# A change to a kernel

A Trainium2 kernel in Tile. Each change is traced through the code before it is run; then its result is given, and at the end why.

## The inputs

From the reference program:

~~~python
D_MODEL = 2048
BATCH = 1
SEQ = 128
DEPTH = 1
DEC_BATCH = 1
DEC_SEQ = 512
PAST_LEN = 128
GRID_W = 64
N_HEADS = 8
QK_NOPE_DIM = 128
ROPE_DIM = 64
V_DIM = 128
KV_RANK = 256
ATTN_W = N_HEADS * V_DIM
CONV_W = D_MODEL - ATTN_W
CONV_K = 3
Q_COLS = N_HEADS * (QK_NOPE_DIM + ROPE_DIM)
IN_COLS = Q_COLS + KV_RANK + ROPE_DIM + 3 * CONV_W
D_FF = -(-8 * D_MODEL // (3 * 256)) * 256
Q_BLOCK = 128
ROPE_THETA = 10000.0
EPS = 1e-6
kernel_name = "hybrid_mla_shortconv_diffusion_step"
_drawn_inputs = setup_inputs
def setup_inputs(seed: int = 0) -> dict:
    key = jax.random.key(seed)
    ks = jax.random.split(key, 24)
    f32 = jnp.float32
    def nrm(k, shape, s=1.0):
        return jax.random.normal(k, shape, f32) * s
    def gain(k, shape):
        return 1.0 + 0.05 * jax.random.normal(k, shape, f32)
    return {
        'x_prompt': nrm(ks[0], (BATCH, SEQ, D_MODEL)),
        'x_sample': nrm(ks[1], (DEC_BATCH, DEC_SEQ, D_MODEL)),
        'cache_ckv': nrm(ks[2], (DEC_BATCH, DEPTH, PAST_LEN, KV_RANK)),
        'cache_krope': nrm(ks[3], (DEC_BATCH, DEPTH, PAST_LEN, ROPE_DIM)),
        'c': nrm(ks[4], (DEC_BATCH, D_MODEL)),
        'c_ctx': nrm(ks[5], (D_MODEL,)),
        'w_ada': nrm(ks[6], (DEPTH, D_MODEL, 6 * D_MODEL), 0.5 * D_MODEL ** -0.5),
        'b_ada': nrm(ks[7], (DEPTH, 6 * D_MODEL), 0.02),
        'g_norm1': gain(ks[8], (DEPTH, D_MODEL)),
        'w_in': nrm(ks[9], (DEPTH, D_MODEL, IN_COLS), D_MODEL ** -0.5),
        'g_kv': gain(ks[10], (DEPTH, KV_RANK)),
        'w_uk': nrm(ks[11], (DEPTH, KV_RANK, N_HEADS, QK_NOPE_DIM), KV_RANK ** -0.5),
        'w_uv': nrm(ks[12], (DEPTH, KV_RANK, N_HEADS, V_DIM), KV_RANK ** -0.5),
        'w_conv': nrm(ks[13], (DEPTH, CONV_K, CONV_W), CONV_K ** -0.5),
        'g_attn_out': gain(ks[14], (DEPTH, ATTN_W)),
        'g_conv_out': gain(ks[15], (DEPTH, CONV_W)),
        'w_out': nrm(ks[16], (DEPTH, D_MODEL, D_MODEL), D_MODEL ** -0.5),
        'g_norm2': gain(ks[17], (DEPTH, D_MODEL)),
        'w_gate_up': nrm(ks[18], (DEPTH, D_MODEL, 2 * D_FF), D_MODEL ** -0.5),
        'w_down': nrm(ks[19], (DEPTH, D_FF, D_MODEL), D_FF ** -0.5),
        'g_final': gain(ks[20], (D_MODEL,)),
    }
def setup_inputs(seed=0):
    import zlib
    import numpy as np
    out = dict(_drawn_inputs(seed))
    spreads = {}
    factors = {'cache_krope': 3.351, 'g_attn_out': 5.654, 'g_conv_out': 5.62, 'g_norm2': 4.099}
    for name, (base, spread) in spreads.items():
        noise = np.random.default_rng([zlib.crc32(name.encode()), seed]).standard_normal(out[name].shape)
        drawn = base * np.exp(spread * noise) if base else spread * noise
        out[name] = __import__('jax').numpy.asarray(drawn.astype(out[name].dtype))
    for name, factor in factors.items():
        out[name] = (out[name] * factor).astype(out[name].dtype)
    return out
~~~

## The kernel

This version passes the check below.

~~~python
from contextlib import ExitStack
import numpy as np
import concourse.bacc as bacc
import concourse.bass as bass
import concourse.tile as tile
from concourse import mybir
from concourse.bass_utils import run_bass_kernel_spmd
F32 = mybir.dt.float32
F32R = mybir.dt.float32r
AF = mybir.ActivationFunctionType
ALU = mybir.AluOpType
AX = mybir.AxisListType
P = 128
D = 2048
KT = D // P
NH = 8
NOPE = 128
ROPE = 64
KVR = 256
CW = 1024
DFF = 5632
NMID = DFF // P
CHUNK = 4
NU = KT // 4
ND_U = (NMID - CHUNK) // 4
WINDOW = KT // 2
JOINS = (0, 1, 2, 3, 8, 9, 10, 11, 16, 17)
S = 512
C = 128
QK = NOPE + ROPE
SCALE = QK ** -0.5
EPS = 1e-6
GRID_W = 64
NR = 57
FIRST = dict(acc=2, aw=2, wr=3, wh=3, wl=3, T1=4, T2=3)
SECOND = dict(wr=3, ws=1, hl=3, T1=4, T2=3)
NEARLY = 8
GROUPS = [(0,), (1,)] + [(k, k + 1) for k in range(2, KT, 2)]
RATES = (0.82, 1.1, 0.83)
PRODUCTS = (("p1", 0, "b11", 322), ("p2", 1, "b21", 322), ("p6", 5, "t2", 322), ("p7", 3, "t3", 322),
            ("p4", 2, "t4", 322), ("p5", 4, "n1", 320), ("p3", 6, "b22", 320))
LAG = 1
_OFF = {}
def _columns(*names):
    n = 0
    for name, w in names:
        _OFF[name] = (n, n + w)
        n += w
    return n
NFIRST = _columns(("bada1", 2 * 32), ("g1", 2 * KT), ("gkv", 2), ("ctx", 2 * P), ("ctxkr", P), ("sel", 4))
NCONST = _columns(("bada2", 2 * 64), ("g2", 2 * KT), ("gattn", 8), ("gconv", 8), ("gfin", KT), ("wconv", 24), ("ident", P))
def build(nc, a):
    with tile.TileContext(nc, schedule_with_timeline_sim=True) as tc, ExitStack() as es:
        pool = es.enter_context(tc.tile_pool(name="sb", bufs=1))
        dram = es.enter_context(tc.tile_pool(name="dr", bufs=1, space=bass.MemoryType.DRAM))
        _emit(nc, tc, pool, dram, a)
def _emit(nc, tc, pool, dram, a):
    V, A, T, G = nc.vector, nc.scalar, nc.tensor, nc.gpsimd
    brief_pools, psums = ExitStack(), ExitStack()
    bpool, bufs = brief_pools.enter_context(tc.tile_pool(name="first", bufs=1, reuse_waits="tile")), FIRST
    psum = psums.enter_context(tc.tile_pool(name="ps", bufs=1, space=bass.MemoryType.PSUM, reuse_waits="tile"))
    def R(dtype=F32, shape=(P, 2, 320), name="r"):
        return pool.tile(list(shape), dtype, name=name, tag="R", bufs=NR)
    def T1(dtype=F32, shape=(P, 2, 320), name="t1"):
        return bpool.tile(list(shape), dtype, name=name, tag="T1", bufs=bufs["T1"])
    def T2(dtype=F32, shape=(P, 2, 320), name="t2"):
        return bpool.tile(list(shape), dtype, name=name, tag="T2", bufs=bufs["T2"])
    def dr(name, shape):
        return dram.tile(list(shape), F32, name=name, tag=name, bufs=1)
    def tagged(tag, shape, n=None, dtype=F32):
        return bpool.tile(list(shape), dtype, name=tag, tag=tag, bufs=n or bufs[tag])
    def small(shape, name, bufs=2):
        return tagged(name, shape, bufs)
    def psA():
        return psum.tile([P, 2, 512], F32, name="psA", tag="psA", bufs=2)
    def psB():
        return psum.tile([P, 512], F32, name="psB", tag="psB", bufs=4)
    def sam(t):
        return t[:, :, 0:256]
    def pro(t):
        return t[:, :, 256:320]
    def row(t):
        return t[:, :, 0:320]
    def two(ap, n):
        return ap.rearrange("p (j n) -> p j n", j=2)
    PARTS = ((0, sam), (1, pro))
    def last_of(engine):
        return next(i for i in reversed(nc.cur_bb.bb.instructions) if i.engine == engine.engine)
    class after:
        def __init__(self, *ins):
            self.c = [tc.issue_after(i) for i in ins]
        def __enter__(self):
            for c in self.c:
                c.__enter__()
        def __exit__(self, *e):
            for c in self.c:
                c.__exit__(*e)
    def split(hi, lo, src):
        A.copy(hi, src)
        return V.tensor_tensor(lo, src, hi.bitcast(F32), op=ALU.subtract)
    def split_mul(hi, lo, src, s):
        A.mul(hi, src, s)
        V.scalar_tensor_tensor(lo, src, s, hi.bitcast(F32), op0=ALU.mult, op1=ALU.subtract)
    def load(src, shape):
        raw = tagged("wr", shape)
        nc.sync.dma_start(raw, src)
        return raw
    def wsplit(raw):
        hi, lo = tagged("wh", raw.shape, dtype=F32R), tagged("wl", raw.shape, dtype=F32R)
        newest[V] = split(hi, lo, raw).ins
        background(2)
        return hi, lo
    def mm3(out, w, x, first, last, n=320, halves=(0, 1)):
        for i, (p, q) in enumerate(((0, 0), (0, 1), (1, 0))):
            for j in halves:
                newest[T] = T.matmul(out[:, j, 0:n], w[p], x[q][:, j, 0:n], start=first and i == 0, stop=last and i == 2).ins
    def fetch(dst, src):
        with after(newest[nc.sync]):
            newest[nc.sync] = nc.sync.dma_start(dst, src).ins
    newest = {}
    cc = R(F32, (P, KT, 2))
    newest[nc.sync] = nc.sync.dma_start(cc, a["cc"]).ins
    const = pool.tile([P, NCONST], F32, name="const")
    const1 = R(F32, (P, NFIRST))
    def cst(name, *dims):
        lo, hi = _OFF[name]
        ap = (const1 if name in ("bada1", "g1", "gkv", "ctx", "ctxkr", "sel") else const)[:, lo:hi]
        if len(dims) == 2:
            ap = ap.rearrange("p (a b) -> p a b", a=dims[0])
        return ap
    ident = cst("ident")
    bada = cst("bada2", 64, 2)
    ones = pool.tile([P, P], F32, name="ones")
    G.memset(ones, 1.0)
    eps = pool.tile([P, 1], F32, name="eps")
    G.memset(eps, EPS)
    sc = pool.tile([P, KT, 2], F32, name="sc")
    scp = R(F32, (P, KT, 32))
    G.memset(scp, 0.0)
    A.activation(sc, cc, AF.Silu)
    A.copy(scp[:, :, 0:2], sc)
    mod1 = pool.tile([P, KT, 2, 2], F32, name="mod1")
    mod2 = pool.tile([P, 64, 2], F32, name="mod2")
    def rstd(ssq, width, halves=(0, 1), out=None):
        out = out or R()
        v, t = T2(), T1()
        for j in halves:
            ps = psB()[:, 0:320]
            T.matmul(ps, ones, ssq[:, j, :], start=True, stop=True)
            A.activation(t[:, j, :], ps, AF.Ln, bias=eps, scale=1.0 / width)
            V.tensor_scalar(v[:, j, :], ps, 1.0 / width, EPS, op0=ALU.mult, op1=ALU.add)
        hs = slice(halves[0], halves[-1] + 1)
        vv, tt, oo = v[:, hs, :], t[:, hs, :], out[:, hs, :]
        A.activation(oo, tt, AF.Exp, scale=-0.5)
        V.tensor_tensor(tt, oo, oo, op=ALU.mult)
        V.scalar_tensor_tensor(tt, tt, -0.5, vv, op0=ALU.mult, op1=ALU.mult)
        V.scalar_tensor_tensor(oo, tt, 1.5, oo, op0=ALU.add, op1=ALU.mult)
        return out
    def add_sq(acc, t, first, e=G):
        if first:
            A.activation(acc, t, AF.Square)
        else:
            q = T2()
            qv = q if len(t.shape) == 3 else q[:, 0, :]
            A.activation(qv, t, AF.Square)
            e.tensor_tensor(acc, acc, qv, op=ALU.add)
    def ada1(g):
        pb = psB()
        for q in range(4):
            if q % 2:
                ws = [R(F32, (P, 2, 256)) for _ in range(2)]
                for i in range(2):
                    fetch(ws[i], a["ada1"][g, q, :, 2 * i:2 * i + 2])
            else:
                w = tagged("wr", (P, 4, 256))
                fetch(w, a["ada1"][g, q])
                ws = [w[:, 0:2], w[:, 2:4]]
            for i in range(2):
                for j in range(4):
                    T.matmul(pb[32 * j:32 * j + 32, 0:P], scp[:, 4 * q + 2 * i + j // 2, :],
                             ws[i][:, j // 2, (j % 2) * P:(j % 2 + 1) * P], start=q + i == 0, stop=q + i == 4)
        if g == 0:
            fetch(const1, a["const1"])
        ev = T2(F32, (P, 256), "ev")
        A.copy(ev[:, 0:P], pb[:, 0:P])
        T.matmul(pb[:, 256:260], ev[:, 0:P], cst("sel"), start=True, stop=True)
        b = cst("bada1").rearrange("p (s k v) -> p k s v", s=2, v=2)[:, g]
        V.tensor_tensor(mod1[:, g], two(pb[:, 256:260], 2), b, op=ALU.add)
        V.scalar_tensor_tensor(mod1[:, g, 1], mod1[:, g, 1], 1.0, cst("g1", KT, 2)[:, g, :], op0=ALU.add, op1=ALU.mult)
    def ada2(b):
        acc = [tagged("acc", (P, 1024)) for _ in range(2)]
        for k in range(KT):
            w = tagged("aw", (P, 1024))
            nc.sync.dma_start(w, a["ada2"][b, k])
            with after(newest[V]):
                for v in range(2):
                    if k == 0:
                        V.tensor_scalar(acc[v], w, sc[:, k, v:v + 1], None, op0=ALU.mult)
                    else:
                        V.scalar_tensor_tensor(acc[v], w, sc[:, k, v:v + 1], acc[v], op0=ALU.mult, op1=ALU.add)
            yield
        with after(newest[T]):
            pb, pt = psB(), psB()
            for h in range(2):
                for v in range(2):
                    for j in range(4):
                        T.matmul(pb[32 * j:32 * j + 32, (2 * h + v) * P:(2 * h + v + 1) * P], ones[:, 0:32],
                                 acc[v][:, (4 * h + j) * P:(4 * h + j + 1) * P], start=True, stop=True)
            ev = T2(F32, (P, 512), "ev")
            A.copy(ev, pb)
        yield
        with after(newest[T]):
            for c in range(4):
                T.transpose(pt[:, c * P:(c + 1) * P], ev[:, c * P:(c + 1) * P], ident)
            col = pt.rearrange("p (h v j x) -> p h j v x", h=2, v=2, j=4)[:, :, :, :, 0]
            fs = slice(8 * b, 8 * b + 8)
            V.tensor_tensor(mod2[:, fs, :].rearrange("p (h j) v -> p h j v", h=2), col,
                            bada[:, fs, :].rearrange("p (h j) v -> p h j v", h=2), op=ALU.add)
            if 4 <= b < 6:
                g = cst("g2", KT, 2)[:, 8 * (b - 4):8 * (b - 4) + 8, :]
                V.scalar_tensor_tensor(mod2[:, fs, :], mod2[:, fs, :], 1.0, g, op0=ALU.add, op1=ALU.mult)
        yield
        yield
    def ada2_steps():
        for b in (0, 1, 2, 4, 3, 5, 6, 7):
            yield from ada2(b)
    steps = ada2_steps()
    credit = [0.0, 0.0]
    def background(n):
        credit[0] += n * credit[1]
        while credit[0] >= 1:
            credit[0] -= 1
            next(steps, None)
    def rest_of_background():
        for _ in steps:
            pass
    def modulate(xk, sh, sc_):
        hi, lo = R(F32R, (P, 2, 322)), R(F32R, (P, 2, 322))
        for v, f in PARTS:
            split_mul(f(hi), f(lo), f(xk), sc_[:, v:v + 1])
        split(hi[:, :, 320:322], lo[:, :, 320:322], sh.unsqueeze(2).broadcast_to([P, 2, 2]))
        return hi, lo
    def scaled(ps, r, out=None):
        t, c2 = out or T1(), small([P, 2], "c2", 3)
        V.tensor_tensor(t, row(ps), r, op=ALU.mult)
        V.tensor_copy(c2, ps[:, :, 320])
        return t, c2
    def finish(ps, r, out=None):
        t, c2 = scaled(ps, r)
        o = R() if out is None else None
        for v, f in PARTS:
            A.activation(f(o) if out is None else out[v], f(t), AF.Identity, bias=c2[:, v:v + 1])
        return o
    hs = []
    part = [None] * NEARLY
    ssq = R()
    for k in GROUPS[0]:
        ada1(k)
    for gi, ks in enumerate(GROUPS):
        ws = {}
        for k in ks:
            x = T1()
            fetch(x, a["x"][k])
            raw = tagged("wr", (P, NEARLY, P))
            fetch(raw, a["w_early"][k])
            hs.append(modulate(x, mod1[:, k, 0], mod1[:, k, 1]))
            add_sq(ssq, x, k == 0)
            ws[k] = wsplit(raw)
        if gi + 1 < len(GROUPS):
            for k in GROUPS[gi + 1]:
                ada1(k)
        for m in range(NEARLY):
            ps = psA()
            for k in ks:
                mm3(ps, [t[:, m, :] for t in ws[k]], hs[k], k == ks[0], k == ks[-1], 322)
            if gi == 0:
                part[m] = R(F32, (P, 2, 322))
                V.tensor_copy(part[m], ps[:, :, 0:322])
            else:
                V.tensor_tensor(part[m], ps[:, :, 0:322], part[m], op=ALU.add)
    r1 = rstd(ssq, D)
    nc.sync.dma_start(const, a["const"])
    cos, sin = R(F32, (P, 2, 256)), R(F32, (P, 2, 256))
    nc.sync.dma_start(cos, a["rope"][0])
    nc.sync.dma_start(sin, a["rope"][1])
    def rope(p):
        o, t = R(), T2(F32, (P, 2, 256))
        V.tensor_tensor(sam(o), sam(p), cos, op=ALU.mult)
        for q in range(4):
            i, o_ = 32 * q, 32 * (q ^ 1)
            V.tensor_tensor(t[o_:o_ + 32], sam(p)[i:i + 32], sin[i:i + 32], op=ALU.mult)
        V.tensor_tensor(sam(o), sam(o), t, op=ALU.add)
        A.copy(pro(o), pro(p))
        return o
    ckv_h, ckv_l = [R(F32R, (P, 640)) for _ in range(2)], [R(F32R, (P, 640)) for _ in range(2)]
    prompt = R(F32, (P, 4, C))
    ckvp = prompt[:, 0:2, :]
    kr_h, kr_l = R(F32R, (P, 640)), R(F32R, (P, 640))
    krp = [prompt[:, 2 + i, :] for i in range(2)]
    qr, qn = [], []
    def early_ckv():
        ps = [finish(part[i], r1) for i in range(2)]
        q = R()
        add_sq(q, ps[0], True)
        add_sq(q, ps[1], False, V)
        rk = rstd(q, KVR)
        ctx = cst("ctx", 2, P)
        for i in range(2):
            n = T1()
            V.scalar_tensor_tensor(n, ps[i], cst("gkv")[:, i:i + 1], rk, op0=ALU.mult, op1=ALU.mult)
            split(ckv_h[i][:, 0:128], ckv_l[i][:, 0:128], ctx[:, i, :])
            split(two(ckv_h[i][:, 128:640], 256), two(ckv_l[i][:, 128:640], 256), sam(n))
            A.copy(two(ckvp[:, i, :], 64), pro(n))
        nc.scalar.dma_start(a["o_ckv"], ckvp)
    def early_kr():
        ko = rope(finish(part[2], r1))
        split(kr_h[:, 0:128], kr_l[:, 0:128], cst("ctxkr"))
        split(two(kr_h[:, 128:640], 256), two(kr_l[:, 128:640], 256), sam(ko))
        for i in range(2):
            G.memset(krp[i], 0.0)
            A.copy(two(krp[i][64 * i:64 * i + 64, :], 64), pro(ko)[64 * i:64 * i + 64])
        nc.scalar.dma_start(a["o_kr"], krp[0][0:64, :])
    def early_qr():
        qr.append(rope(finish(part[3 + len(qr)], r1)))
    def early_qn():
        qn.append(finish(part[7], r1))
    early = [early_ckv, early_kr, early_qr, early_qr, early_qr, early_qr, early_qn]
    def proj(w, xs, pieces=(0, 1), n=320):
        ps = psA()
        for i in pieces:
            ws = wsplit(load(w[:, 8 * i:8 * i + 8], (P, 8, P)))
            for k in range(8):
                mm3(ps, [t[:, k, :] for t in ws], xs[8 * (i - pieces[0]) + k], k == 0 and i == pieces[0],
                    k == 7 and i == pieces[-1], n)
        return ps
    def seq(t):
        return two(t[:, 0:S], 256), two(t[:, S:640], 64)
    credit[1] = RATES[0]
    wcv = cst("wconv", 8, 3)
    conv = [dr(f"conv{c}", (P, 640)) for c in range(8)]
    cssq = R()
    for c in range(8):
        z, y = T2(F32, (P, 640)), T2(F32, (P, 640))
        finish(proj(a["w_rest"][3 * c], hs, n=322), r1, seq(z))
        t, c2 = scaled(proj(a["w_rest"][3 * c + 1], hs, n=322), r1)
        for v, f in PARTS:
            V.scalar_tensor_tensor(seq(z)[v], f(t), c2[:, v:v + 1], seq(z)[v], op0=ALU.add, op1=ALU.mult)
        A.mul(y, z, wcv[:, c, 1:2])
        for lo, hi in ((0, S), (S, 640)):
            V.scalar_tensor_tensor(y[:, lo + 1:hi], z[:, lo:hi - 1], wcv[:, c, 0:1], y[:, lo + 1:hi],
                                   op0=ALU.mult, op1=ALU.add)
            V.scalar_tensor_tensor(y[:, lo:hi - 1], z[:, lo + 1:hi], wcv[:, c, 2:3], y[:, lo:hi - 1],
                                   op0=ALU.mult, op1=ALU.add)
        t, c2 = scaled(proj(a["w_rest"][3 * c + 2], hs, n=322), r1, R())
        for v, f in PARTS:
            V.scalar_tensor_tensor(f(t), f(t), c2[:, v:v + 1], seq(y)[v], op0=ALU.add, op1=ALU.mult)
        nc.scalar.dma_start(two(conv[c], 320), t)
        if early:
            early.pop(0)()
        add_sq(cssq, t, c == 0)
    credit[1] = RATES[1]
    for h in range(1, NH):
        qn.append(finish(proj(a["w_rest"][23 + h], hs, n=322), r1))
    del hs
    rc = rstd(cssq, CW, out=cssq)
    def kv_pair(pr):
        raw = load(a["w_kv"][pr], (P, 2, 2, 256))
        both = wsplit(raw)
        uk, uv = [t[:, 0] for t in both], [t[:, 1] for t in both]
        pk = R(F32, (P, 5, C))
        def keys(e):
            cs = slice(e * P, (e + 1) * P)
            ps = psA()
            for r in range(2):
                mm3(ps, [t[:, r, cs] for t in uk], (two(ckv_h[r], 320), two(ckv_l[r], 320)), r == 0, r == 1)
            kh, kl = R(F32R), R(F32R)
            split(kh, kl, row(ps))
            pb = psB()
            for r in range(2):
                T.matmul(pb[:, 0:C], raw[:, 0, r, cs], ckvp[:, r, :], start=r == 0, stop=r == 1)
            kp = pk[:, e, :]
            A.copy(kp, pb[:, 0:C])
            return kh, kl, kp
        vh, vl = [R(F32R, (P, 5, P)) for _ in range(2)], [R(F32R, (P, 5, P)) for _ in range(2)]
        for t0 in (0, 2, 4):
            n = min(2, 5 - t0)
            pb = psB()
            pv = pb.rearrange("p (t e d) -> p t e d", t=2, e=2)
            for t in range(t0, t0 + n):
                out = pb[:, (t - t0) * 256:(t - t0 + 1) * 256]
                ts = slice(t * P, (t + 1) * P)
                for r in range(2):
                    T.matmul(out, ckv_h[r][:, ts], uv[0][:, r, :], start=r == 0, stop=False)
                    T.matmul(out, ckv_h[r][:, ts], uv[1][:, r, :], start=False, stop=False)
                    T.matmul(out, ckv_l[r][:, ts], uv[0][:, r, :], start=False, stop=r == 1)
            for e in range(2):
                split(vh[e][:, t0:t0 + n, :], vl[e][:, t0:t0 + n, :], pv[:, 0:n, e, :])
        pb = psB()
        for r in range(2):
            T.matmul(pb[:, 0:256], ckvp[:, r, :], raw[:, 1, r, :], start=r == 0, stop=r == 1)
        vp = pk[:, 2:4, :].rearrange("p a b -> p (a b)")
        A.copy(vp, pb[:, 0:256])
        qp = pk[:, 4, :]
        A.mul(two(qp, 64), pro(qr[pr]), SCALE)
        return keys, [(vh[e], vl[e], vp[:, e * P:(e + 1) * P]) for e in range(2)], qp
    def q_split(h):
        pr, e = h // 2, h % 2
        qh, ql, qs = R(F32R, (P, S)), R(F32R, (P, S)), R(F32R, (P, S))
        split_mul(two(qh, 256), two(ql, 256), sam(qn[h]), SCALE)
        a0, b0 = 64 * e, 64 * (1 - e)
        split_mul(two(qs[a0:a0 + 64, :], 256), two(qs[b0:b0 + 64, :], 256), sam(qr[pr])[a0:a0 + 64], SCALE)
        qp = small([P, C], "qnp")
        A.mul(two(qp, 64), pro(qn[h]), SCALE)
        return qh, ql, qs, qp
    anchor = []
    def softmax(s, p):
        nm, sm = small([P, 1], "nm", 3), small([P, 1], "sm", 3)
        i = V.tensor_reduce(nm, s, axis=AX.XY if len(s.shape) == 3 else AX.X, op=ALU.max, negate=True)
        anchor[:] = [A.activation(p, s, AF.Exp, bias=nm, accum_out=sm).ins, i.ins]
        V.reciprocal(sm, sm)
        V.tensor_scalar(p, p, sm, None, op0=ALU.mult)
    attn = []
    assq = R()
    def scores(h, k, q, qrp, j):
        kh, kl, kp = k
        qh, ql, qs, qnp = q
        out = []
        for t in (2 * j, 2 * j + 1):
            ts = slice(t * P, (t + 1) * P)
            ps = psA()
            for i, (st, mv) in enumerate(((qh, kh), (qh, kl), (ql, kh), (qs, two(kr_h, 320)), (qs, two(kr_l, 320)))):
                for i2 in range(2):
                    T.matmul(ps[:, i2, 0:320], st[:, ts], mv[:, i2, :], start=i == 0, stop=i == 4)
            p = R()
            softmax(row(ps), p)
            out.append(p.rearrange("p a b -> p (a b)"))
        if j:
            pb = psB()
            T.matmul(pb[:, 0:C], qnp, kp, start=True, stop=False)
            T.matmul(pb[:, 0:C], qrp, krp[h % 2], start=False, stop=True)
            p = small([P, C], "pp")
            softmax(pb[:, 0:C], p)
            out.append(p)
        return out
    def values(h, v, j, p):
        vh, vl, vp = v
        if j == 0:
            attn.append(R())
        o = attn[h]
        po = psB()
        for k0 in (0, 2, 4):
            n = min(2, 5 - k0)
            pb = psB()
            for k in range(n):
                for t in range(2):
                    T.transpose(pb[:, k * 256 + t * P:k * 256 + (t + 1) * P], p[t][:, (k0 + k) * P:(k0 + k + 1) * P], ident)
            ph, pl = T1(F32R, (P, 2, 256)), T2(F32R, (P, 2, 256))
            split(ph[:, 0:n, :], pl[:, 0:n, :], two(pb, 256)[:, 0:n, :])
            for k in range(n):
                for i, (st, mv) in enumerate(((vh, ph), (vh, pl), (vl, ph))):
                    T.matmul(po[:, 0:256], st[:, k0 + k, :], mv[:, k, :], start=k0 + k == 0 and i == 0,
                             stop=k0 + k == 4 and i == 2)
        A.copy(o[:, j, 0:256], po[:, 0:256])
        if j:
            pb = psB()
            T.transpose(pb[:, 0:C], p[2], ident)
            pt = small([P, C], "pt")
            A.copy(pt, pb[:, 0:C])
            T.matmul(pb[:, 256:256 + C], vp, pt, start=True, stop=True)
            A.copy(pro(o), two(pb[:, 256:256 + C], 64))
            add_sq(assq, o, h == 0)
    def gain(t, g):
        hl = R(F32R), R(F32R)
        split_mul(*hl, t, g)
        return hl
    credit[1] = 0.0
    kv = kv_pair(0)
    k = kv[0](0)
    with after(last_of(A), last_of(V)):
        q = q_split(0)
    late = []
    todo = []
    for h in range(NH):
        for j in range(2):
            p = scores(h, k, q, kv[2], j)
            todo.append((h, kv[1][h % 2], j, p))
            if len(todo) > LAG:
                values(*todo.pop(0))
            if h == 6 and j == 0:
                late = list(anchor)
            if h < 6:
                next(steps)
            if j == 0 and h + 1 < NH:
                with after(*anchor):
                    kv2 = kv_pair(h // 2 + 1) if h % 2 else kv
                    k2, q2 = kv2[0]((h + 1) % 2), q_split(h + 1)
        if h + 1 < NH:
            kv, k, q = kv2, k2, q2
    while todo:
        values(*todo.pop(0))
    def add_gated(ps, r, m):
        t = T1()
        V.tensor_tensor(t, row(ps), r, op=ALU.mult)
        for v, f in PARTS:
            V.scalar_tensor_tensor(f(x1[m]), f(t), mod2[:, m, v:v + 1], f(x1[m]), op0=ALU.mult, op1=ALU.add)
    x1 = []
    credit[1] = RATES[2]
    na = []
    with after(*late):
        nv = []
        for k in range(8):
            t = R()
            nc.sync.dma_start(t, two(conv[k], 320))
            nv.append(gain(t, cst("gconv")[:, k:k + 1]))
        for m in range(KT):
            ps = proj(a["w_out"][m], nv, (0,))
            x1.append(R())
            nc.sync.dma_start(x1[m], a["x"][m])
            add_gated(ps, rc, m)
            if m >= 8:
                with after(last_of(A), last_of(V)):
                    na.append(gain(attn.pop(0), cst("gattn")[:, m - 8:m - 7]))
            if m == 12:
                with after(newest[T]):
                    ra = rstd(assq, CW, out=assq)
    del nv
    def sums(b1, b2, n):
        ta, tb = T1(F32, (P, 2, n)), T2(F32, (P, 2, n))
        V.tensor_tensor(ta[:, 0], b1[:, 1], b2[:, 1], op=ALU.subtract)
        V.tensor_tensor(ta[:, 1], b1[:, 1], b1[:, 0], op=ALU.subtract)
        V.tensor_tensor(tb[:, 0], b2[:, 1], ta[:, 1], op=ALU.subtract)
        V.tensor_tensor(tb[:, 1], b2[:, 0], tb[:, 0], op=ALU.subtract)
        return ta, tb
    def named(one, b, ta, tb):
        out = {"b11": (one[:, 0], one[:, 1])}
        for (hi, lo), names in ((b, ("b21", "b22")), (ta, ("t3", "n1")), (tb, ("t2", "t4"))):
            for k, name in enumerate(names):
                out[name] = hi[:, k], lo[:, k]
        return out
    def splits(b1, b2, n):
        ta, tb = sums(b1, b2, n)
        one = R(F32R, (P, 2, n))
        split(one[:, 0], one[:, 1], b1[:, 0])
        parts = []
        for t in (b2, ta, tb):
            parts.append((R(F32R, (P, 2, n)), R(F32R, (P, 2, n))))
            split(*parts[-1], t)
        return named(one, *parts)
    ssq = R()
    hs, us = [], []
    x1d = [dr(f"x1_{m}", (P, 640)) for m in range(KT)]
    rest_of_background()
    credit[1] = 0.0
    for m in range(KT):
        add_gated(proj(a["w_out"][m], na, (1,)), ra, m)
        add_sq(ssq, x1[m], m == 0, G if m < KT - 2 else V)
        u = (T1 if m % 2 else T2)(F32, (P, 2, 322))
        for v, f in PARTS:
            A.mul(f(u), f(x1[m]), mod2[:, 32 + m, v:v + 1])
        G.tensor_copy(u[:, 0, 320:322], mod2[:, 16 + m, :])
        G.memset(u[:, 1, 320:322], 0.0)
        nc.scalar.dma_start(two(x1d[m], 320), x1[m])
        us.append(u)
        if m % 2:
            hs.append(splits(*us, 322))
            us = []
    del na, x1
    psums.close()
    psum = psums.enter_context(tc.tile_pool(name="ps8", bufs=1, space=bass.MemoryType.PSUM, reuse_waits="tile"))
    brief_pools.close()
    bpool, bufs = brief_pools.enter_context(tc.tile_pool(name="second", bufs=1, reuse_waits="tile")), SECOND
    def psB():
        return psum.tile([P, 512], F32, name="bank", tag="bank", bufs=8)
    def weights(src):
        b, q = tagged("wr", (P, 2, 4, P)), tagged("ws", (P, 2, 4, P))
        nc.sync.dma_start(b, src)
        hl = tagged("hl", (P, 2, 2, 7, P), dtype=F32R)
        hi, lo = hl[:, 0], hl[:, 1]
        split(hi[:, :, 0:3], lo[:, :, 0:3], b[:, :, 1:4])
        V.tensor_tensor(q[:, :, 0:2], b[:, :, 1:4:2], b[:, :, 0:1].broadcast_to([P, 2, 2, P]), op=ALU.add)
        V.tensor_tensor(q[:, :, 2], q[:, :, 1], b[:, :, 1], op=ALU.add)
        V.tensor_tensor(q[:, :, 3], q[:, :, 2], b[:, :, 2], op=ALU.add)
        newest[V] = split(hi[:, :, 3:7], lo[:, :, 3:7], q).ins
        background(2)
        return hi, lo
    def seven(units):
        ps = {}
        for u, (src, xs) in enumerate(units):
            w = weights(src)
            for name, i, x, n in PRODUCTS:
                if u == 0:
                    ps[name] = psB()
                n = min(n, xs[0][x][0].shape[-1])
                for kp in range(2):
                    for t, (p, q) in enumerate(((0, 0), (0, 1), (1, 0))):
                        newest[T] = T.matmul(ps[name][:, 0:n], w[p][:, kp, i, :], xs[kp][x][q][:, 0:n],
                                             start=u + kp + t == 0, stop=u == len(units) - 1 and kp + t == 3).ins
        return ps
    parts = [dr(f"parts{i}", (P, 7, 640)) for i in range(2 * ND_U)]
    plain = [dr(f"plain{i}", (P, 2, 640)) for i in range(CHUNK)]
    def keep(dst, hi, t):
        A.copy(hi, t)
        V.tensor_tensor(t.bitcast(F32R), t, hi.bitcast(F32), op=ALU.subtract)
        nc.scalar.dma_start(two(dst[0], 320), hi.bitcast(F32))
        nc.scalar.dma_start(two(dst[1], 320), t)
    for i in range(NMID):
        ps = seven([(a["w_gu"][i, u], hs[2 * u:2 * u + 2]) for u in range(NU)])
        if i == 0:
            with after(newest[T]):
                r2 = rstd(ssq, D, out=ssq)
        e, g, up = T1(F32, (P, 2, 322)), T1(F32, (P, 2, 322)), T2(F32, (P, 2, 322))
        u2, u3, u4 = e[:, 0], e[:, 1], e[:, 0, 0:320]
        A.copy(u2, ps["p1"][:, 0:322])
        V.tensor_tensor(g[:, 0], ps["p2"][:, 0:322], u2, op=ALU.add)
        V.tensor_tensor(u2, u2, ps["p6"][:, 0:322], op=ALU.subtract)
        V.tensor_tensor(u3, u2, ps["p7"][:, 0:322], op=ALU.subtract)
        V.tensor_tensor(up[:, 0], ps["p4"][:, 0:322], u3, op=ALU.subtract)
        V.tensor_tensor(u4, u2[:, 0:320], ps["p5"][:, 0:320], op=ALU.subtract)
        V.tensor_tensor(up[:, 1, 0:320], ps["p5"][:, 0:320], u3[:, 0:320], op=ALU.subtract)
        V.tensor_tensor(g[:, 1, 0:320], ps["p3"][:, 0:320], u4, op=ALU.add)
        G.tensor_tensor(row(g), row(g), r2, op=ALU.mult)
        G.tensor_tensor(row(up), row(up), r2, op=ALU.mult)
        for v, f in PARTS:
            A.activation(f(g), f(g), AF.Silu, bias=g[:, 0, 320 + v:321 + v])
            V.scalar_tensor_tensor(f(up), f(up), up[:, 0, 320 + v:321 + v], f(g), op0=ALU.add, op1=ALU.mult)
        if i >= NMID - CHUNK:
            d = plain[i - NMID + CHUNK]
            keep((d[:, 0], d[:, 1]), T2(F32R), row(up))
        elif i % 2 == 0:
            b1 = up
        else:
            d = parts[i // 2]
            one = T2(F32R)
            split(one[:, 0], one[:, 1], b1[:, 0, 0:320])
            nc.scalar.dma_start(two(d[:, 0], 320), one.bitcast(F32))
            for k, t in enumerate((up, *sums(row(b1), row(up), 320))):
                keep((d[:, 2 * k + 1], d[:, 2 * k + 2]), T1(F32R), row(t))
    del hs, r2, ssq, b1
    there = {}
    visits = JOINS[-1] + WINDOW
    for n in range(visits):
        mp = n % (KT // 2)
        for u in range(ND_U):
            if JOINS[u] == n:
                there[u] = []
                for i in (2 * u, 2 * u + 1):
                    ts = [R(F32R) for _ in range(7)]
                    for k, t in enumerate(ts):
                        nc.gpsimd.dma_start(t, two(parts[i][:, k], 320))
                    there[u].append(named(ts[0], *zip(ts[1::2], ts[2::2])))
        ps = seven([(a["w_down"][u, n - JOINS[u]], xs) for u, xs in there.items()])
        for u in list(there):
            if n == JOINS[u] + WINDOW - 1:
                del there[u]
        ps = {k: p[:, 0:320] for k, p in ps.items()}
        e, ya, yb = T1(), T1(), T2()
        u2, u3 = e[:, 0], e[:, 1]
        A.copy(u2, ps["p1"])
        V.tensor_tensor(ya[:, 0], ps["p2"], u2, op=ALU.add)
        V.tensor_tensor(u2, u2, ps["p6"], op=ALU.subtract)
        V.tensor_tensor(u3, u2, ps["p7"], op=ALU.subtract)
        V.tensor_tensor(yb[:, 0], ps["p4"], u3, op=ALU.subtract)
        V.tensor_tensor(u2, u2, ps["p5"], op=ALU.subtract)
        V.tensor_tensor(yb[:, 1], ps["p5"], u3, op=ALU.subtract)
        V.tensor_tensor(ya[:, 1], ps["p3"], u2, op=ALU.add)
        for i, t in enumerate((ya, yb)):
            m = 2 * mp + i
            for v, f in PARTS:
                A.mul(f(t), f(t), mod2[:, 48 + m, v:v + 1])
            nc.gpsimd.dma_start(two(x1d[m], 320), t, accum_op=ALU.add)
    mids = [(R(F32R), R(F32R)) for _ in range(CHUNK)]
    for i in range(CHUNK):
        for k, t in enumerate(mids[i]):
            nc.gpsimd.dma_start(t, two(plain[i][:, k], 320))
    ws = []
    for mp in range(8):
        raw = tagged("wr", (P, 2, CHUNK, P))
        nc.sync.dma_start(raw, a["w_tail"][mp])
        for e in range(2):
            ws.append((R(F32R, (P, CHUNK, P)), R(F32R, (P, CHUNK, P))))
            split(*ws[-1], raw[:, e])
    x1 = [R() for _ in range(KT)]
    for i in range(KT):
        m = (2 * visits + i) % KT
        nc.sync.dma_start(x1[m], two(x1d[m], 320))
    def rstd_tokens(ssq, n):
        ps, c = psB(), n // P
        v, t, y = (small([P, 3], s, 1)[:, 0:c] for s in ("rv", "rt", "ry"))
        col = ps[:, n:n + c]
        for i in range(c):
            T.matmul(col[:, i:i + 1], ssq[:, i * P:(i + 1) * P], ones[:, 0:1], start=True, stop=True)
        A.activation(t, col, AF.Sqrt, bias=eps, scale=1.0 / D)
        V.tensor_scalar(v, col, 1.0 / D, EPS, op0=ALU.mult, op1=ALU.add)
        V.reciprocal(y, t)
        V.tensor_tensor(t, y, y, op=ALU.mult)
        V.scalar_tensor_tensor(t, t, -0.5, v, op0=ALU.mult, op1=ALU.mult)
        V.scalar_tensor_tensor(y, t, 1.5, y, op0=ALU.add, op1=ALU.mult)
        for i in range(c):
            T.matmul(ps[:, i * P:(i + 1) * P], y[:, i:i + 1].broadcast_to([P, P]), ident, start=True, stop=True)
        return ps[:, 0:n]
    def out_y(ms, cs, n, off, rf):
        o = T1(F32, (P, len(ms), n))
        for i, m in enumerate(ms):
            V.scalar_tensor_tensor(two(o[:, i], n // 2), x1[m][:, :, cs], cst("gfin")[:, m:m + 1], two(rf, n // 2),
                                   op0=ALU.mult, op1=ALU.mult)
        nc.sync.dma_start(a["o_y"][:, ms[0]:ms[-1] + 1, off:off + n], o)
    rf = None
    for c0, c1, off in ((128, 320, 0), (0, 128, 384)):
        n = 2 * (c1 - c0)
        fssq = R(F32, (P, n))
        for m in range(KT):
            pb = psB()
            for kk in range(CHUNK):
                for i, (p, q) in enumerate(((0, 0), (0, 1), (1, 0))):
                    T.matmul(two(pb[:, 0:n], n // 2), ws[m][p][:, kk, :], mids[kk][q][:, :, c0:c1],
                             start=kk + i == 0, stop=kk == CHUNK - 1 and i == 2)
            newest[T] = last_of(T)
            for v, lo, hi in ((0, c0, min(c1, 256)), (1, 256, c1)):
                if lo < hi:
                    xo = x1[m][:, :, lo:hi]
                    V.scalar_tensor_tensor(xo, two(pb[:, 0:n], n // 2)[:, :, lo - c0:hi - c0], mod2[:, 48 + m, v:v + 1], xo,
                                           op0=ALU.mult, op1=ALU.add)
            sq = two(fssq if m == 0 else T2(F32, (P, n)), n // 2)
            A.activation(sq, x1[m][:, :, c0:c1], AF.Square)
            newest[V] = last_of(V)
            if m:
                e = V if m > KT - 3 else G
                e.tensor_tensor(two(fssq, n // 2), two(fssq, n // 2), sq, op=ALU.add)
            if off and m == 2:
                with after(newest[T]):
                    rf = rstd_tokens(last, 384)
            if off and 4 <= m < KT - 2:
                with after(newest[V]):
                    for i in range((m - 4) * KT // 10, (m - 3) * KT // 10):
                        out_y([i], slice(128, 320), 384, 0, rf)
        last = fssq
    rf = rstd_tokens(last, 256)
    for ms in ([0], [1], [2, 3], [4, 5], [6, 7], [8, 9], [10, 11], [12, 13], [14], [15]):
        out_y(ms, slice(0, 128), 256, 384, rf)
    psums.close()
    brief_pools.close()
def _cols(w, m):
    return np.ascontiguousarray(w.reshape(KT, P, m, P).transpose(2, 1, 0, 3))
def _blocks(w):
    return np.stack([w[..., 0, 1, :], w[..., 0, 0, :], w[..., 1, 0, :], w[..., 1, 1, :]], axis=-2)
def _feat(v):
    return v.reshape(-1, P).T
def _select():
    s = np.zeros((P, 4), np.float32)
    for j in range(4):
        for v in range(2):
            s[32 * j + v, 2 * (j % 2) + v] = 1.0
    return s
def _tables():
    rows = S // GRID_W
    row = np.repeat(np.arange(rows, dtype=np.float32), GRID_W)
    col = np.tile(np.arange(GRID_W, dtype=np.float32), rows)
    nf = ROPE // 4
    inv = np.float32(10000.0) ** (-np.arange(nf, dtype=np.float32) / np.float32(nf))
    ang = np.concatenate([row[:, None] * inv, col[:, None] * inv], axis=-1).astype(np.float32)
    cos, sin = np.cos(ang).T, np.sin(ang).T
    return np.ascontiguousarray(np.stack([np.concatenate([cos] * 4), np.concatenate([sin, -sin] * 2)])
                                .reshape(2, P, 2, 256).astype(np.float32))
def _arrays(i):
    i = {k: np.asarray(v) for k, v in i.items()}
    d = {}
    xs, xp = i["x_sample"][0], i["x_prompt"][0]
    x = np.concatenate([xs[:256], xp[:64], xs[256:], xp[64:]])
    d["x"] = np.ascontiguousarray(x.T.reshape(KT, P, 2, 320))
    dup = lambda v: np.repeat(_feat(v)[:, :, None], 2, axis=2).reshape(P, -1)
    ctxT = i["cache_ckv"][0, 0].T
    krT = i["cache_krope"][0, 0].T
    bada = dup(i["b_ada"][0])
    d["const1"] = np.ascontiguousarray(np.concatenate([
        bada[:, :64], dup(i["g_norm1"][0]), _feat(i["g_kv"][0]),
        ctxT.reshape(2, P, P).transpose(1, 0, 2).reshape(P, -1),
        np.concatenate([krT, krT]),
        _select(),
    ], axis=1))
    d["const"] = np.ascontiguousarray(np.concatenate([
        bada[:, 64:], dup(i["g_norm2"][0]), _feat(i["g_attn_out"][0]), _feat(i["g_conv_out"][0]), _feat(i["g_final"]),
        i["w_conv"][0].T.reshape(8, P, 3).transpose(1, 0, 2).reshape(P, -1),
        np.eye(P, dtype=np.float32),
    ], axis=1))
    d["cc"] = np.ascontiguousarray(np.stack([_feat(i["c"][0]), _feat(i["c_ctx"])], axis=2))
    wa = i["w_ada"][0]
    d["ada1"] = np.ascontiguousarray(wa[:, :2 * D].reshape(4, 4, P, 2, KT, P).transpose(4, 0, 2, 1, 3, 5)
                                     .reshape(KT, 4, P, 4, 256))
    d["ada2"] = np.ascontiguousarray(wa[:, 2 * D:].reshape(KT, P, 8, 1024).transpose(2, 0, 1, 3))
    w = i["w_in"][0]
    o1 = NH * QK
    o2 = o1 + KVR
    o3 = o2 + ROPE
    heads = w[:, :o1].reshape(D, NH, QK)
    kr = w[:, o2:o3]
    early = np.concatenate([w[:, o1:o2], kr, kr, heads[:, :, NOPE:].reshape(D, -1), heads[:, :NEARLY - 7, :NOPE].reshape(D, -1)], axis=1)
    d["w_early"] = np.ascontiguousarray(early.reshape(KT, P, NEARLY, P))
    bg, cg, u = (w[:, o3 + n * CW:o3 + (n + 1) * CW].reshape(D, 8, P) for n in range(3))
    trip = np.stack([u, cg, bg], axis=2).reshape(D, -1)
    d["w_rest"] = _cols(np.concatenate([trip, heads[:, NEARLY - 7:, :NOPE].reshape(D, -1)], axis=1), 39 - NEARLY)
    uk, uv = i["w_uk"][0].reshape(2, P, 4, 256), i["w_uv"][0].reshape(2, P, 4, 256)
    d["w_kv"] = np.ascontiguousarray(np.stack([uk, uv]).transpose(3, 2, 0, 1, 4))
    wo = i["w_out"][0]
    d["w_out"] = _cols(np.concatenate([wo[CW:], wo[:CW]]), KT)
    gu = i["w_gate_up"][0].reshape(NU, 2, 2, P, 2, NMID, P).transpose(5, 0, 3, 1, 2, 4, 6)
    d["w_gu"] = np.ascontiguousarray(_blocks(gu))
    wd = i["w_down"][0]
    dn = wd[:ND_U * 4 * P].reshape(ND_U, 2, 2, P, KT // 2, 2, P).transpose(0, 4, 3, 1, 2, 5, 6)
    order = (np.array(JOINS)[:, None] + np.arange(WINDOW)) % (KT // 2)
    d["w_down"] = np.ascontiguousarray(_blocks(dn[np.arange(ND_U)[:, None], order]))
    d["w_tail"] = np.ascontiguousarray(wd[ND_U * 4 * P:].reshape(CHUNK, P, 8, 2, P).transpose(2, 1, 3, 0, 4))
    d["rope"] = _tables()
    return d
_OUTS = {"o_y": (P, KT, S + C), "o_ckv": (P, 2, C), "o_kr": (ROPE, C)}
def kernel(**inputs):
    arrays = _arrays(inputs)
    nc = bacc.Bacc("TRN2", target_bir_lowering=False, num_devices=1, dynamic_dma_scratch_size=1024)
    aps = {n: nc.dram_tensor(n, v.shape, F32, kind="ExternalInput").ap() for n, v in arrays.items()}
    for n, s in _OUTS.items():
        aps[n] = nc.dram_tensor(n, s, F32, kind="ExternalOutput").ap()
    build(nc, aps)
    res = run_bass_kernel_spmd(nc, [arrays], core_ids=[0]).results[0]
    y = res["o_y"].transpose(1, 0, 2).reshape(D, S + C)
    a, b = y[:, :384].reshape(D, 2, 192), y[:, 384:].reshape(D, 2, P)
    ys = np.ascontiguousarray(np.concatenate([b, a[:, :, :P]], axis=2).reshape(D, S).T)[None]
    yp = np.ascontiguousarray(a[:, :, P:].reshape(D, C).T)[None]
    ckv = np.ascontiguousarray(res["o_ckv"].transpose(2, 1, 0).reshape(C, KVR))[None, None]
    kr = np.ascontiguousarray(res["o_kr"].T)[None, None]
    return yp, ys, ckv, kr
~~~

## The check

Each version is built for the chip and then run in the instruction-level simulator with its race detector on. The run must end, and the outputs must be finite and agree with the reference within bounds. A version can fail by a data race, a semaphore race, a deadlock, NaN or inf, wrong values, a read of memory that it has not written, or a refusal by the build. The simulator fills memory that was never written with NaN and refuses most reads of bytes that still belong to an earlier tile. Tile gives a tile its slot at its first write; tiles of one tag take their slots in the order in which the code first writes them, while other ready work may be reordered; a deadlock over slots is found when the kernel is built.

## Change 1, to the kernel above

~~~diff
--- before.py
+++ after.py
@@ -39,6 +39,7 @@
 RATES = (0.82, 1.1, 0.83)
 PRODUCTS = (("p1", 0, "b11", 322), ("p2", 1, "b21", 322), ("p6", 5, "t2", 322), ("p7", 3, "t3", 322),
             ("p4", 2, "t4", 322), ("p5", 4, "n1", 320), ("p3", 6, "b22", 320))
+LASTING = (10, 11, 12, 13)
 LAG = 1
 _OFF = {}
 def _columns(*names):
@@ -47,7 +48,7 @@
         _OFF[name] = (n, n + w)
         n += w
     return n
-NFIRST = _columns(("bada1", 2 * 32), ("g1", 2 * KT), ("gkv", 2), ("ctx", 2 * P), ("ctxkr", P), ("sel", 4))
+NFIRST = _columns(("bada1", 2 * 32), ("g1", 2 * KT), ("gkv", 2), ("ctx", 2 * P), ("ctxkr", P), ("sel", 2))
 NCONST = _columns(("bada2", 2 * 64), ("g2", 2 * KT), ("gattn", 8), ("gconv", 8), ("gfin", KT), ("wconv", 24), ("ident", P))
 def build(nc, a):
     with tile.TileContext(nc, schedule_with_timeline_sim=True) as tc, ExitStack() as es:
@@ -176,14 +177,15 @@
                 fetch(w, a["ada1"][g, q])
                 ws = [w[:, 0:2], w[:, 2:4]]
             for i in range(2):
-                for j in range(4):
-                    T.matmul(pb[32 * j:32 * j + 32, 0:P], scp[:, 4 * q + 2 * i + j // 2, :],
-                             ws[i][:, j // 2, (j % 2) * P:(j % 2 + 1) * P], start=q + i == 0, stop=q + i == 4)
+                for j in range(2):
+                    c = 64 * i + 32 * j
+                    T.matmul(pb[c:c + 32, 0:256], scp[:, 4 * q + 2 * i + j, :], ws[i][:, j, :], start=q == 0, stop=q == 3)
         if g == 0:
             fetch(const1, a["const1"])
         ev = T2(F32, (P, 256), "ev")
-        A.copy(ev[:, 0:P], pb[:, 0:P])
-        T.matmul(pb[:, 256:260], ev[:, 0:P], cst("sel"), start=True, stop=True)
+        A.copy(ev, pb[:, 0:256])
+        for i in range(2):
+            T.matmul(pb[:, 256 + 2 * i:258 + 2 * i], ev[:, i * P:(i + 1) * P], cst("sel"), start=True, stop=True)
         b = cst("bada1").rearrange("p (s k v) -> p k s v", s=2, v=2)[:, g]
         V.tensor_tensor(mod1[:, g], two(pb[:, 256:260], 2), b, op=ALU.add)
         V.scalar_tensor_tensor(mod1[:, g, 1], mod1[:, g, 1], 1.0, cst("g1", KT, 2)[:, g, :], op0=ALU.add, op1=ALU.mult)
@@ -469,8 +471,8 @@
             T.matmul(pb[:, 256:256 + C], vp, pt, start=True, stop=True)
             A.copy(pro(o), two(pb[:, 256:256 + C], 64))
             add_sq(assq, o, h == 0)
-    def gain(t, g):
-        hl = R(F32R), R(F32R)
+    def gain(t, g, brief=False):
+        hl = [tagged(tag, (P, 2, 320), dtype=F32R) if brief else R(F32R) for tag in ("acc", "aw")]
         split_mul(*hl, t, g)
         return hl
     credit[1] = 0.0
@@ -498,12 +500,13 @@
             kv, k, q = kv2, k2, q2
     while todo:
         values(*todo.pop(0))
-    def add_gated(ps, r, m):
+    def add_gated(x, ps, r, m):
         t = T1()
         V.tensor_tensor(t, row(ps), r, op=ALU.mult)
         for v, f in PARTS:
-            V.scalar_tensor_tensor(f(x1[m]), f(t), mod2[:, m, v:v + 1], f(x1[m]), op0=ALU.mult, op1=ALU.add)
-    x1 = []
+            V.scalar_tensor_tensor(f(x), f(t), mod2[:, m, v:v + 1], f(x), op0=ALU.mult, op1=ALU.add)
+        nc.scalar.dma_start(two(x1d[m], 320), x)
+    x1d = [dr(f"x1_{m}", (P, 640)) for m in range(KT)]
     credit[1] = RATES[2]
     na = []
     with after(*late):
@@ -513,13 +516,12 @@
             nc.sync.dma_start(t, two(conv[k], 320))
             nv.append(gain(t, cst("gconv")[:, k:k + 1]))
         for m in range(KT):
-            ps = proj(a["w_out"][m], nv, (0,))
-            x1.append(R())
-            nc.sync.dma_start(x1[m], a["x"][m])
-            add_gated(ps, rc, m)
+            x = R()
+            nc.sync.dma_start(x, a["x"][m])
+            add_gated(x, proj(a["w_out"][m], nv, (0,)), rc, m)
             if m >= 8:
                 with after(last_of(A), last_of(V)):
-                    na.append(gain(attn.pop(0), cst("gattn")[:, m - 8:m - 7]))
+                    na.append(gain(attn.pop(0), cst("gattn")[:, m - 8:m - 7], m > 13))
             if m == 12:
                 with after(newest[T]):
                     ra = rstd(assq, CW, out=assq)
@@ -548,23 +550,27 @@
         return named(one, *parts)
     ssq = R()
     hs, us = [], []
-    x1d = [dr(f"x1_{m}", (P, 640)) for m in range(KT)]
     rest_of_background()
     credit[1] = 0.0
+    x1 = {}
     for m in range(KT):
-        add_gated(proj(a["w_out"][m], na, (1,)), ra, m)
-        add_sq(ssq, x1[m], m == 0, G if m < KT - 2 else V)
-        u = (T1 if m % 2 else T2)(F32, (P, 2, 322))
+        for i in range(m, min(m + 2, KT)):
+            if i not in x1:
+                x1[i] = R()
+                nc.sync.dma_start(x1[i], two(x1d[i], 320))
+        x = x1[m]
+        add_gated(x, proj(a["w_out"][m], na, (1,)), ra, m)
+        add_sq(ssq, x, m == 0, G if m < KT - 2 else V)
+        u = (R if m in LASTING else T1 if m % 2 else T2)(F32, (P, 2, 322))
         for v, f in PARTS:
-            A.mul(f(u), f(x1[m]), mod2[:, 32 + m, v:v + 1])
+            A.mul(f(u), f(x), mod2[:, 32 + m, v:v + 1])
         G.tensor_copy(u[:, 0, 320:322], mod2[:, 16 + m, :])
         G.memset(u[:, 1, 320:322], 0.0)
-        nc.scalar.dma_start(two(x1d[m], 320), x1[m])
         us.append(u)
         if m % 2:
             hs.append(splits(*us, 322))
             us = []
-    del na, x1
+    del na, x1, x
     psums.close()
     psum = psums.enter_context(tc.tile_pool(name="ps8", bufs=1, space=bass.MemoryType.PSUM, reuse_waits="tile"))
     brief_pools.close()
@@ -746,10 +752,10 @@
 def _feat(v):
     return v.reshape(-1, P).T
 def _select():
-    s = np.zeros((P, 4), np.float32)
+    s = np.zeros((P, 2), np.float32)
     for j in range(4):
         for v in range(2):
-            s[32 * j + v, 2 * (j % 2) + v] = 1.0
+            s[32 * j + v, v] = 1.0
     return s
 def _tables():
     rows = S // GRID_W
~~~

### Trace

**Step 1. Hunks in order.**
- `LASTING = (10, 11, 12, 13)` is new.
- `("sel", 2)` narrows `const1` by two columns, and `_select` returns (P, 2).
- `ada1` gives each K tile its own 32-partition strip of `pb`, 256 columns wide. `ev` is copied over 256 columns and two `sel` matmuls follow.
- `gain` gets `brief`, which takes hi from tag "acc" and lo from tag "aw" (two slots each in `FIRST`).
- `add_gated` takes `x` and stores it to `x1d[m]`. `x1d` is created earlier.
- The first `w_out` loop holds a transient `x` (tag R), and calls `gain` with `m > 13` as `brief`.
- The second loop reloads `x1[i]` from `x1d[i]`, and takes `u` from R when `m in LASTING`.

**Step 2. Does `ada1` still sum properly?**
`c = 64 * i + 32 * j` gives strips 0, 32, 64, 96, and strip 2i+j receives K tile 4q+2i+j. The host layout (KT, 4, P, 4, 256) puts that tile in axis 3, with shift and scale columns in the last 256.
- q=0 starts each strip. PSUM bits are cleared per bank and quadrant, so the four starts do not disturb one another (the Trainium skill's PSUM page). q=3 ends them.
- All 128 × 256 elements that `A.copy(ev, pb[:, 0:256])` reads are written.
- The `sel` matmul gives out[x, v] = Σ_j ev[32j+v, 128i+x], matching `s[32 * j + v, v] = 1.0`. The second start clears bits, not the data in 256:258, and neither group accumulates further.

Values hold.

**Step 3. Narrow `sel`.**
`_columns` counts 2 and the host concatenates 2 columns. "sel" is last, so no other offset moves. Closed.

**Step 4. `x1d` as a round trip.**
`nc.scalar.dma_start(two(x1d[m], 320), x)` writes in the first loop. The second loop's `nc.sync.dma_start(x1[i], two(x1d[i], 320))` reads the same tile, and the second `add_gated` stores again. These are Tile DRAM tiles, so the write, read and rewrite are tracked. The later accumulating DMA sees the second store, which covers the whole tile. `last_of(A)` may now name a DMA on the Activation queue, which is still an instruction of that engine. No fault.

**Step 5. Does tag R (57 slots) still turn over?**
`na` holds 12 R tiles (m = 8..13) instead of 16.
- At m=12: `hs` 42, `ssq` 1, `na` 12, x1[12], x1[13] make 57, so `u` of m=12 is the 58th. It must await a release.
- `na` is released after proj 15. That needs psA twice more, freed by `add_gated` of 12 and 13, whose `x` tiles are already present and whose T1 tiles precede any blocked T1 tile.

So `na` can drain first. This place closes under reordering.

**Step 6. Who else holds "acc" and "aw" when the brief gains are written?**
`ada2(b)` takes both "acc" slots at its first step and uses them until `T.matmul(... ones[:, 0:32], acc[v]...)`. It takes one "aw" tile per k. A block yields 16 + 1 + 2 = 19 times; eight blocks make 152 steps. The question is where the generator stands at m=14.
- First stage: `credit[1]` is 0, so no steps.
- Conv loop: 8 × 3 × 2 = 48 `wsplit` calls, each adding 2 × 0.82 = 1.64, total 78.72.
- qn loop: 7 × 2 = 14 calls at 2.2, total 30.8. Sum 109.52, so 109 steps with 0.52 left.
- Attention: the rate is 0, and `if h < 6: next(steps)` adds 12. Sum 121.
- First `w_out` loop: one `wsplit` per m at 1.66. After m=14's proj: 0.52 + 15 × 1.66 = 25.42, so 25 steps. Sum 146.

Block 7 owns steps 134 to 152; its k=0..15 are steps 134 to 149, and its matmuls with `acc` are step 150. After m=14's proj, k=0..12 have been emitted. Both "acc" slots belong to block 7.

**Step 7. Follow gain 14 from there.**
`split_mul` first writes hi, `A.mul(hi, src, s)`, a third live "acc" tile. It needs block 7's `acc[0]` released, which happens only after step 150. Step 150 is emitted in `rest_of_background()`, after both brief gains in the code.
Lateness alone is not a cycle, since the scheduler may run other ready work first. The cycle question is whether step 150 depends on something behind gain 14.
- Step 150 reads `acc` after k=13, 14 and 15. Those are steps 147 and 148 (m=15: 27.08 gives 27 steps, sum 148) and 149 (in `rest_of_background`).
- Each does `w = tagged("aw", ...)` and `nc.sync.dma_start(w, a["ada2"][b, k])`.
- Gain 14's lo is an "aw" tile whose first write, `V.scalar_tensor_tensor(lo, src, s, hi.bitcast(F32), ...)`, stands in the code before those DMAs.

Tiles of one tag are first written in code order, so the k=13 DMA must follow the lo write of gain 14. That write reads hi. Hi awaits an "acc" slot, which awaits step 150, which awaits k=13.

The loop is: hi(14) → `acc` release → step 150 → k=13 "aw" → lo(14) → hi(14).

**Step 8. Can anything break the loop?**
- A slack error in step 6 would have to exceed three steps: the generator would need step 149 before gain 14, and it stands at 146. `RATES` is unchanged, and `background` has no other caller before this point; the second caller, in `weights`, comes later.
- The second "acc" slot holds block 7's `acc[1]`, also read at step 150.
- Block 6's tiles do not help, since block 7's k=0 has already been emitted at step 134 (13 steps into this loop, m=7: 0.52 + 13.28 = 13.8). They are rightly ahead of the gains.
- Gain 15 needs the other slots and sits behind the same loop.

Nothing frees it, and the cycle does not depend on timing.

**Step 9. Remaining places.**
- F32R tiles of 2560 bytes fit the 4096-byte "acc" and "aw" slots, so there is no space growth.
- `u` from R with shape (P, 2, 322) equals other R tiles in size.
- `del na, x1, x` names exist.

**Step 10. Weighing.**
The arithmetic, the constants and the DRAM round trip all close. The certain fault is the slot cycle between "acc" and "aw": the brief gains at m=14 and 15 are placed amid block 7 of `ada2`, the first of them three "aw" loads before its accumulators are consumed. Slots are assigned at build, so the forecast is a deadlock found there, before any value is computed. The residual doubt lies in whether the order within "aw" is strictly held as stated.

Verdict before the run: it deadlocks (chance of passing: 8 in 100).

### Result

The version deadlocked.

~~~text
DeadlockException: Deadlock detected!
Tile acc_9334 (needed by I-9336, InstActivation from kernel.py::103) is waiting for a slot of tag 'acc' (without tag= or offset=, a tile's tag is its name) of pool 'first' (bufs=2); all of that tag's slots are held by acc_8755, acc_8756.
Tile wh_9678 (needed by I-9680, InstTensorCopy from kernel.py::100) is waiting for a slot of tag 'wh' (without tag= or offset=, a tile's tag is its name) of pool 'first' (bufs=3); all of that tag's slots are held by wh_9449, wh_9517, wh_9608.
Tile wr_9928 (needed by I-9929, InstDMACopy from kernel.py::107) is waiting for a slot of tag 'wr' (without tag= or offset=, a tile's tag is its name) of pool 'first' (bufs=3); all of that tag's slots are held by wr_9676, wr_9767, wr_9837.
Tile psA_9605 (needed by I-9612, InstMatmult from kernel.py::117) is waiting for a slot of tag 'psA' (without tag= or offset=, a tile's tag is its name) of pool 'ps' (bufs=2); all of that tag's slots are held by psA_9446, psA_9514.
If the tiles on a line above must be live at the same time, raise bufs= for their tag or give some of them another tag.
  line 827, in kernel: build(nc, aps)
  line 54, in build: with tile.TileContext(nc, schedule_with_timeline_sim=True) as tc, ExitStack() as es:
~~~

## Trying a fix

Step 7 found it: `acc_9334` is gain 14's hi, and `acc_8755`, `acc_8756` are block 7's accumulators. Block 7 must finish before that gain. Step 5 omitted `ra`: 42 + `ssq` + `ra` + 12 + `x1[12]` fill R's 57, so `x1[13]` deadlocks too while `u` 12 is R.

~~~diff
--- before.py
+++ after.py
@@ -40,5 +40,5 @@
 PRODUCTS = (("p1", 0, "b11", 322), ("p2", 1, "b21", 322), ("p6", 5, "t2", 322), ("p7", 3, "t3", 322),
             ("p4", 2, "t4", 322), ("p5", 4, "n1", 320), ("p3", 6, "b22", 320))
-LASTING = (10, 11, 12, 13)
+LASTING = (10, 11)
 LAG = 1
 _OFF = {}
@@ -520,4 +520,6 @@
             nc.sync.dma_start(x, a["x"][m])
             add_gated(x, proj(a["w_out"][m], nv, (0,)), rc, m)
+            if m == 14:
+                rest_of_background()
             if m >= 8:
                 with after(last_of(A), last_of(V)):
~~~

All uses of block 7's "acc" and "aw" tiles now precede both brief gains. With `u` 12 in T2, `x1[12]` can leave and give `x1[13]` its slot; `add_gated` of 13 then frees psA for proj 15, which releases `na`. The final R count is 56 + `ssq` = 57, once `ra` and `x1[15]` are gone. Values and space are unchanged. The main risk is a miscounted T1, T2 or R tile in that tight stretch. Chance of passing: 77 in 100.

The patched version passed the check.

The run confirms that draining `ada2` before gain 14, with `u` 12 and 13 off R, builds and computes rightly in the simulator; the version was not run on a chip. "`x1[13]` deadlocks too" is false: `add_gated` frees psA with its first multiply, which reads no `x`. So, by this count, cutting `LASTING` was unneeded; the cut gives up half of that hunk. The drain cures the cycle by emitting the last six steps of `ada2` before gain 14 instead of spreading them over what follows. The later `rest_of_background()` is now empty and can go.

## Why change 1 failed

The rule that decides it is the check's own: tiles of one tag are first written in code order. A tile that waits for a release therefore closes a cycle when that release depends on a first write that comes later, in the same tag, than the first write of a partner tile that cannot be written before the waiting tile. Here the partner is gain 14's lo, in "aw".

Before the change every gain took both tiles from R, and "acc" and "aw" served `ada2` alone. Block 7 could then finish in `rest_of_background()`, after the gains.

On a chip. The build stops while the instructions are being ordered, so no program exists and nothing reaches a chip.

On a chip. The build stops while the instructions are being ordered, so no program exists and nothing reaches a chip.

The trace in hindsight. Steps 6 and 7 decided it; the recount gives 109, 121 and 146 steps, and step 150 for the matmuls.

Step 8 is right that block 7's k=0 was emitted at step 134, since m = 7 is the eighth trip. Its "would have to exceed three steps" is one too many: 149 less 146 is three, so an error of three would have been enough.

Step 5's 42 for `hs` is right for six pairs of seven tiles, but its total of 57 leaves out `ra`, which is `assq`, an R tile. So `x1[13]` is already the 58th and has to wait, against "whose `x` tiles are already present". Its conclusion still holds: `V.tensor_tensor(t, row(ps), r, op=ALU.mult)` frees a psA tile without reading `x`, so proj 15 can run and release `na` while `x1[13]` waits. The patched version kept `u` 12 and 13 out of R, so its run did not test that.

The result settles step 10's doubt about the order within "aw" only in part; the message names the "acc" wait, not the "aw" link.

To carry over. When a tile is moved onto a tag that an interleaved generator still uses, count how far the generator has run at that line, and check that no release the new tile awaits depends on a later first write in its own tag, or in the tag of a tile whose first write needs the new tile.
